# A change to a kernel

A Trainium2 kernel in raw Bass. Each change is traced through the code before it is run; then its result is given, and at the end why.

## The inputs

From the reference program:

~~~python
D_MODEL = 1024
BATCH = 1
SEQ = 1024
DEPTH = 1
MEM_LEN = 256
NORM_EPS = 1e-6
MLA_HEADS = 8
MLA_NOPE_DIM = 64
MLA_ROPE_DIM = 32
MLA_QK_DIM = MLA_NOPE_DIM + MLA_ROPE_DIM
MLA_V_DIM = 64
MLA_Q_RANK = 192
MLA_KV_RANK = 128
ROPE_BASE = 10000.0
Q_BLOCK = 128
HG_HEADS = 4
HG_KEY_DIM = 128
HG_VAL_DIM = 128
HG_CHUNK = 64
MLA_WIDTH = MLA_HEADS * MLA_V_DIM
HG_FWIDTH = HG_HEADS * HG_KEY_DIM
HG_WIDTH = HG_HEADS * HG_VAL_DIM
MIX_WIDTH = MLA_WIDTH + HG_WIDTH
IN_SIZES = (MLA_Q_RANK, MLA_KV_RANK, MLA_ROPE_DIM, HG_FWIDTH, HG_FWIDTH, HG_FWIDTH, HG_WIDTH, HG_WIDTH)
IN_WIDTH = sum(IN_SIZES)
X_HEADS = 4
X_HEAD_DIM = D_MODEL // X_HEADS
MOE_GROUPS = 8
MOE_PER_GROUP = 8
MOE_EXPERTS = MOE_GROUPS * MOE_PER_GROUP
MOE_TOP_K = 2
MOE_HIDDEN = 256
MOE_BLOCK = 128
_first_inputs = first_inputs
SSM_GROUP = 16
SSM_WIDTH = D_MODEL // 2
SSM_GROUPS = SSM_WIDTH // SSM_GROUP
SSM_STATE = 64
CONV_WIDTH = D_MODEL
CONV_K = 3
D_FF = 4 * D_MODEL
DT_MIN = 1e-3
DT_MAX = 1e-1
def setup_inputs(seed=0):
    out = dict(first_inputs(seed))
    for name, value in second_inputs(seed + 1).items():
        if name != "x":
            out[name + "_2"] = value
    return out
def setup_inputs(seed=0):
    import zlib
    import numpy as np
    out = dict(_drawn_inputs(seed))
    spreads = {}
    factors = {'norm_ffn': 8.0,
     'moe_w_group': 3.831,
     'moe_b_group': 8.0,
     'moe_w_expert': 4.103,
     'moe_b_expert': 8.0,
     'moe_w_gate': 3.809,
     'moe_w_up': 3.583,
     'moe_w_down': 3.585,
     'norm_mix_g_2': 59.373,
     'b_in_2': 59.419,
     'lam_re_2': 64.0,
     'lam_im_2': 64.0,
     'log_dt_2': 64.0,
     'ssm_b_re_2': 64.0,
     'ssm_b_im_2': 64.0,
     'ssm_c_re_2': 64.0,
     'ssm_c_im_2': 64.0,
     'ssm_d_2': 200.0,
     'w_glu_a_2': 3.276,
     'w_glu_b_2': 23.905,
     'conv_b_2': 200.0,
     'norm_mlp_g_2': 200.0,
     'norm_final_g_2': 22.885}
    for name, (base, spread) in spreads.items():
        noise = np.random.default_rng([zlib.crc32(name.encode()), seed]).standard_normal(out[name].shape)
        drawn = base * np.exp(spread * noise) if base else spread * noise
        out[name] = jnp.asarray(drawn.astype(out[name].dtype))
    for name, factor in factors.items():
        out[name] = (out[name] * factor).astype(out[name].dtype)
    return out
~~~

## The kernel

This version passes the check below. Parts that the changes do not touch are left out, as marked.

~~~python
import math
from contextlib import ExitStack
import numpy as np
import concourse.bass as bass
from concourse import mybir
P = 128
F32 = mybir.dt.float32
F32R = mybir.dt.float32r
BF16 = mybir.dt.bfloat16
I32 = mybir.dt.int32
ALU = mybir.AluOpType
ACT = mybir.ActivationFunctionType
AX = mybir.AxisListType.X
T = 1024
NT = T // P
D = 1024
KD = D // P
EPS = 1e-6
CH = 512
# ... lines 20 to 22 left out
HALF = ROPE // 2
ROPE_BASE = 10000.0
HH, HK = 4, 128
LEVELS = 7
# ... lines 27 to 29 left out
G, PG, E, EH = 8, 8, 64, 256
# ... lines 31 to 46 left out
    def __init__(self, eng, sem, tally):
        self.eng, self.sem, self.tally = eng, sem, tally
# ... lines 49 to 67 left out
    def hold_sem(self, name):
        return self.ctx.enter_context(self.nc.semaphore(name))
    def recycle(self, most=60):
        if len(self.live) > most:
            self.spent += self.live
            self.live = []
# ... lines 74 to 92 left out
    rows = a["x"][0].rearrange("(m p) d -> p m d", p=P)
    c.x_in = [c.hold_sem(f"x{m}_in") for m in range(NT)]
    c.gain_in = c.hold_sem("first_gain_in")
# ... lines 96 to 127 left out
def norm_transpose(c, name, src, dst, gain, tiles, keep=None):
# ... lines 129 to 131 left out
        junk = sbuf(ctx, nc, f"{name}_junk", [P, D])
        ssq = sbuf(ctx, nc, f"{name}_ssq", [P, tiles])
        rstd = sbuf(ctx, nc, f"{name}_rstd", [P, tiles])
        normed = sbuf(ctx, nc, f"{name}_normed", [P, 2, D])
        ps = psum(ctx, nc, f"{name}_ps", 4)
        squared, scale_ready, row_ready, turned, evacuated = [
            c.sem(f"{name}_{x}") for x in ("squared", "scale_ready", "row_ready", "turned", "evacuated")]
# ... lines 139 to 185 left out
def norm_split(c, name, src, dst, gain, tiles, room=None, loads=(), arrived=None, fetch=None,
               gain_in=None, ahead=None, first=None, stream=None, following=None, sums_of=None):
# ... lines 188 to 192 left out
    rows = lambda n: blocks[n][0][:, blocks[n][1]]
    part = lambda n, i: blocks[n][2][i][:, :, blocks[n][1] * P:(blocks[n][1] + 1) * P]
    with ExitStack() as ctx:
        ssq = sbuf(ctx, nc, f"{name}_ssq", [P, tiles])
        rstd = sbuf(ctx, nc, f"{name}_rstd", [P, tiles])
        if room is None:
            room = sbuf(ctx, nc, f"{name}_room", [P, 3 * D])[:]
        junk, normed = room[:, 2 * D:3 * D], room[:, 0:2 * D].rearrange("p (b d) -> p b d", b=2)
        ps = psum(ctx, nc, f"{name}_ps", 8)
        summed, rooted, inverted, row_ready, turned, high_ready, evacuated = [c.sem(f"{name}_{x}") for x in (
            "summed", "rooted", "inverted", "row_ready", "turned", "high_ready", "evacuated")]
# ... lines 204 to 207 left out
        sums = lambda m: ps[:, 2 * (m % 4):2 * (m % 4) + 2, :].rearrange("p b (k t) -> p (b k) t", t=P)
# ... lines 209 to 309 left out
    def __init__(self, w, rows, src, evacuate, engine, tokens=None, then=None, finish=None, after=0,
                 ready=None, tiles=None, places=None):
        self.tiles, self.places = tiles, places
        self.w, self.rows, self.evacuate, self.engine, self.then = w, rows, evacuate, engine, then
        self.src, self.nk, self.finish, self.after, self.ready = src, w.shape[1], finish, after, ready
        self.tokens = tokens or (lambda b: slice(b * P, (b + 1) * P))
class Stream:
    def __init__(self, c, ctx, name, kp=2, cuts=2, at=None):
        self.c, self.kp, self.cuts, self.started, self.precut = c, kp, cuts, 0, 0
        raw, cut = [P, 2, kp, CH], [P, cuts, 2, kp, CH]
# ... lines 320 to 328 left out
    def begin(self, sp, jobs):
        for s, (_, _, w) in enumerate(self.pieces(jobs)[:2]):
            self.load(sp, s, w)
        self.started = 2
# ... lines 333 to 335 left out
        raw, (high, _) = self.first_pieces(self.pieces(jobs)[0][2])
# ... lines 337 to 339 left out
        raw, (high, low) = self.first_pieces(self.pieces(jobs)[0][2])
        dve.wait_ge(ready, 1)
        self.c.nc.vector.tensor_tensor(low.bitcast(F32R), raw, high, ALU.subtract).then_inc(done, 1)
def project(c, name, stream, jobs, banks=8, source=None, source_at=0, side=None, following=None, fetch=None, tail=None,
            busy=(0, 0)):
# ... lines 345 to 347 left out
    n, started, before, precut = len(pieces), stream.started, list(c.arrivals), stream.precut
# ... lines 349 to 351 left out
    stream.started = stream.precut = 0
# ... lines 353 to 356 left out
        ps = psum(ctx, nc, f"{name}_ps", banks if side and side.banks else 8)
# ... lines 358 to 520 left out
        ps = psum(ctx, nc, f"{name}_ps", 8)
        turned, high_ready, emptied = [c.sem(f"{name}_{x}") for x in ("turned", "high_ready", "emptied")]
        sums = lambda n: ps[:, n % 8].rearrange("p (k t) -> p k t", t=P)
# ... lines 524 to 547 left out
        ps = psum(ctx, nc, f"{name}_ps", 8)
        turned = c.sem(f"{name}_turned")
        out = [c.sem(f"{name}_out{e}") for e in range(2)]
        def run(eng, copy, parity):
            for n in range(parity, len(items), 2):
                eng.wait_ge(turned, n + 1)
                evacuate(n, ps[:, n % 8], copy).then_inc(out[parity], 1)
# ... lines 555 to 587 left out
        scored, bias_ready, probs_ready, turned, mixed, stored = [
            c.sem(f"{name}_{x}") for x in
            ("scored", "bias_ready", "probs_ready", "turned", "mixed", "stored")]
# ... lines 591 to 692 left out
        scored, bias_ready, probs_ready, scaled, turned, mixed, stored = [
            c.sem(f"{name}_{x}") for x in
            ("scored", "bias_ready", "probs_ready", "scaled", "turned", "mixed", "stored")]
# ... lines 696 to 847 left out
def wide_norm(c, name, x, junk, ssq, width, gain, store=None):
# ... lines 849 to 916 left out
        ps = psum(ctx, nc, "hg_ps", 8)
# ... lines 918 to 921 left out
        merged, turned, copied, update, stepped, summed, evacuated = [per_slot(n) for n in (
            "merged", "turned", "copied", "update", "stepped", "summed", "evacuated")]
# ... lines 924 to 1110 left out
    banks, ps, piece = 0, None, 0
    def turn(self, steps, s, share):
        self.piece = 10 ** 6 if s is None else s
# ... lines 1114 to 1133 left out
    def __init__(self, c, name, x, dst, gain, gain_in, rows, junk, ssq, rstd):
        self.c, self.nc, self.x, self.dst, self.gain, self.gain_in = c, c.nc, x, dst, gain, gain_in
        self.rows, self.junk, self.ssq, self.rstd = rows, junk, ssq, rstd
        self.summed, self.rooted, self.inverted, self.row_ready, self.turned, self.high_ready, self.split = [
            c.hold_sem(f"{name}_rows_{n}") for n in (
                "summed", "rooted", "inverted", "row_ready", "turned", "high_ready", "split")]
    def row(self, m):
        return self.rows[m % len(self.rows)]
    def sums(self, m):
        ps, b = (self.tail_ps, 2 * m) if m < NT // 2 else (self.ps, 4 + 2 * (m % 2))
        return ps[:, b:b + 2].rearrange("p b (k t) -> p (b k) t", t=P)
    def part(self, m, i):
        return self.dst[i][:, :, m * P:(m + 1) * P]
    def root(self, act, m):
        self.nc.scalar.activation(self.junk, self.x[:, m].rearrange("p (a b) -> p a b", a=self.junk.shape[1]),
                                  ACT.Square, accum_out=self.ssq[:, m:m + 1]).then_inc(self.summed, 1)
        act.wait_ge(self.summed, m + 1)
        self.nc.scalar.activation(self.rstd[:, m:m + 1], self.ssq[:, m:m + 1], ACT.Sqrt, bias=self.c.eps[:, 0:1],
                                  scale=1.0 / D).then_inc(self.rooted, 1)
# ... lines 1153 to 1167 left out
    def high(self, act, m):
        act.wait_ge(self.turned, m + 1)
        self.nc.scalar.activation(self.part(m, 0).bitcast(F32R), self.sums(m), ACT.Copy).then_inc(self.high_ready, 1)
# ... lines 1171 to 1174 left out
    def beside_sums(self, act, added, before):
        for m in range(NT):
            act.wait_ge(added, before + m + 1)
            self.root(act, m)
            if m >= 5:
                self.high(act, m - 5)
        self.high(act, 3)
# ... lines 1182 to 1190 left out
    def turned_after(self, pe, added, before):
        for m in range(NT // 2):
            pe.wait_ge(added, before + 2 * m + 2)
            self.turn_row(pe, m)
    def last_stores(self, sp):
        pass
# ... lines 1197 to 1216 left out
        self.rstd, self.under = small[:, 0:2], small[:, 2]
        self.gain, self.other = gains
# ... lines 1219 to 1221 left out
        take = lambda i: room[:, i * half:(i + 1) * half].rearrange("p (m d) -> p m d", d=HALF)
        self.ang, self.t, self.tables = take(0), take(1), [take(2 + i) for i in range(4)]
        self.pos = room[:, 6 * half:6 * half + NT]
        self.junk = room[:, 7 * half:7 * half + QR + KVR + ROPE]
# ... lines 1226 to 1262 left out
        nc.scalar.activation(self.lb1, self.lb, ACT.Sigmoid, scale=-1.0).then_inc(self.bounded, 1)
# ... lines 1264 to 1318 left out
    at = [0]
    def take(n):
        at[0] += n
        return scratch[:, at[0] - n:at[0]]
# ... lines 1323 to 1341 left out
        turned, w_in, q_made, kv_made, tables_made = [c.sem(f"prep_{n}") for n in (
            "turned", "weights_in", "q_made", "kv_made", "tables_made")]
# ... lines 1344 to 1352 left out
        def bank(item, eng=None):
# ... lines 1354 to 1550 left out
def mix_first(c, a, x):
    nc = c.nc
    with ExitStack() as ctx:
        s = lambda n, shape, dt=F32: sbuf(ctx, nc, n, shape, dt)
        hT, high = twins(ctx, nc, "mix_hT", "mix_high", [P, KD, T])
# ... lines 1556 to 1565 left out
        lies = lambda n, shape, kb: nc.alloc_sbuf_tensor_at(n, shape, F32, offset=home + 1024 * kb)
        with ExitStack() as hg:
# ... lines 1568 to 1602 left out
            with low_:
                stream = Stream(c, low_, "mix_w", kp=1, cuts=3)
                low_.enter_context(nc.sbuf_tensor("mix_small", [P, (behind[0] - nc.sbuf_base) // 4], F32))
# ... lines 1606 to 1649 left out
            def fetch(sp):
                sp.dma_start(x[:], a["x"][0].rearrange("(m p) d -> p m d", p=P)).then_inc(back, 16)
                c.memory.fetch(sp)
# ... lines 1653 to 1656 left out
def add_jobs(c, src, w, x, back=None):
    nc = c.nc
    def add(i):
        at = slice(i * CH, (i + 1) * CH)
# ... lines 1661 to 1671 left out
        at = nc.sbuf_top - self.TOP
# ... lines 1673 to 1680 left out
        self.junk = nc.alloc_sbuf_tensor_at("x_mem_junk", [P, D], F32, offset=at - 4 * D)
        self.ssq = nc.alloc_sbuf_tensor_at("x_mem_ssq", [P, MEM // P], F32, offset=at - 4 * D - 32)
        self.rstd = nc.alloc_sbuf_tensor_at("x_mem_rstd", [P, MEM // P], F32, offset=at - 4 * D - 64)
        self.stream = Stream(c, None, "x_w", at=self.stream_at)
    def fetch(self, sp):
        a = self.a
        for t, src in ((self.mem[:], a["mem"][0].rearrange("(m p) d -> p m d", p=P)),
                       (self.gains[:, 0], a["norm_mem"].to_broadcast([P, D])),
                       (self.gains[:, 1], a["norm_cross"].to_broadcast([P, D]))):
            sp.dma_start(t, src).then_inc(self.fetched, 16)
class MemoryTurned(Side):
    def __init__(self, c, rows):
        self.c, self.nc, self.rows = c, c.nc, rows
        self.summed, self.rooted, self.inverted, self.row_ready, self.turned, self.high_ready, self.split = [
            c.sem(f"x_mem_{n}") for n in (
                "summed", "rooted", "inverted", "row_ready", "turned", "high_ready", "split")]
    def sums(self, m):
        return self.tail_ps[:, 2 * m:2 * m + 2].rearrange("p b (k t) -> p (b k) t", t=P)
# ... lines 1699 to 1732 left out
    def beside_sums(self, act, added, before):
        for m in range(MEM // P):
            act.wait_ge(self.turned, m + 1)
            self.nc.scalar.activation(self.part(m, 0).bitcast(F32R), self.sums(m), ACT.Copy).then_inc(
                self.high_ready, 1)
    def after_sum(self, dve, b):
        if b is None:
            for m in range(MEM // P):
                dve.wait_ge(self.high_ready, m + 1)
                self.nc.vector.tensor_tensor(self.part(m, 1).bitcast(F32R), self.sums(m), self.part(m, 0),
                                             ALU.subtract).then_inc(self.split, 1)
    def last_stores(self, sp):
        pass
# ... lines 1746 to 1759 left out
    def sums(self, m):
        return self.ps[:, 2 * (m % 3):2 * (m % 3) + 2].rearrange("p b (k t) -> p (b k) t", t=P)
# ... lines 1762 to 1798 left out
    def __init__(self, c, kv, q, ssq, q_ssq, squares, junk, gain, other):
        self.c, self.kv, self.q, self.ssq, self.q_ssq, self.gain, self.other = c, kv, q, ssq, q_ssq, gain, other
        self.squares, self.junk = squares, junk
        self.dve = self.act = None
        self.summed, self.rooted, self.q_summed = [c.hold_sem(f"x_k_{n}") for n in ("summed", "rooted", "q_summed")]
# ... lines 1804 to 2027 left out
        def fetch(sp):
            with nc.allow_non_contiguous_dma("small parameters"):
                for t, src in small:
                    sp.dma_start(t, src).then_inc(small_in, 16)
# ... lines 2032 to 2065 left out
    def beside_sums(self, act, added, before):
        for m in range(self.ROOTED):
            act.wait_ge(added, before + m + 1)
            self.root(act, m, self.rows[:, BUFS - 1])
    def after_sum(self, dve, b):
        if b in (2, 4):
            self.scale(dve, b // 2 - 1, self.rows[:, b // 2 - 1])
    def turned_after(self, pe, added, before):
        pass
    def gpsimd(self, pool):
        pass
    def last_stores(self, sp):
        with self.nc.allow_non_contiguous_dma("small parameters"):
            sp.dma_start(self.gain[:], self.a["norm_ffn"][0].rearrange("(p k) -> p k", p=P)).then_inc(
                self.gain_loaded, 16)
# ... lines 2081 to 2086 left out
def router(c, a, x, gain, w1, w2, slot_tok, slot_row, oend, weights, xn, early, following):
# ... lines 2088 to 2100 left out
    with ExitStack() as ctx:
# ... lines 2102 to 2116 left out
        prod, low, dst = [room[:, i * NT * E:(i + 1) * NT * E].rearrange("p (m e) -> p m e", e=E) for i in (0, 0, 1)]
# ... lines 2118 to 2124 left out
        both, ones, before = s("rt_both", [P, NT, E], BF16), s("rt_ones", [P, P], BF16), s("rt_before", [P, P], BF16)
# ... lines 2126 to 2129 left out
        loaded, turned, evacuated, made, taken, back, logits_ready = [
# ... lines 2131 to 2137 left out
        sums = lambda m: ps[:, 2 * (m % 2):2 * (m % 2) + 2, :].rearrange("p b (k t) -> p (b k) t", t=P)
# ... lines 2139 to 2141 left out
        def take(act, h):
            act.wait_ge(made, 4 * (h + 1))
            nc.scalar.activation(lgT[:, h * CH:(h + 1) * CH], ps_l[:NE, h], ACT.Copy).then_inc(taken, 1)
        blocks = following(base, list(c.live), (ps[:, 0:2], ps[:, 2:4], ps_b[:, 0:1], ps_l))
        with nc.Block() as block:
# ... lines 2147 to 2177 left out
            def _(act):
                def root(m):
                    if m >= BUF:
                        act.wait_ge(turned, m - BUF + 1)
                        act.wait_ge(kept[m % BUF], 16 * (m // BUF))
                    ahead_rows.root(act, m, row(m))
# ... lines 2184 to 2203 left out
                def scale(m):
                    ahead_rows.scale(dve, m, row(m))
# ... lines 2206 to 2365 left out
class Gathers:
    def __init__(self, c, name, sem, xn, slot_tok, depth, rows, itok):
        self.nc, self.xn, self.slot_tok, self.depth, self.rows, self.itok = c.nc, xn, slot_tok, depth, rows, itok
        self.gathered = [sem(f"{name}_gathered{b}") for b in range(depth)]
        self.cleared, self.indexed, self.gathers = [sem(f"{name}_{x}") for x in ("cleared", "indexed", "gathers")]
        self.rows_turned = None
    def gather(self, pool, n, b, column):
        nc, d = self.nc, self.depth
        if column is not None:
            source = self.slot_tok[:, bass.ds(column if isinstance(column, int) else pool.snap(column), 1)]
# ... lines 2376 to 2384 left out
class ExpertSteps:
    def __init__(self, c, ctx, name, a, xn, y, gain, slot_tok, slot_row, depth, small, parts, slots, weights, gathers, like=None, base=0, banks=None):
# ... lines 2387 to 2424 left out
    def scatter(self, pool, n, b, column, use):
        source = self.slot_row[:, bass.ds(column if isinstance(column, int) else pool.snap(column), 1)]
# ... lines 2427 to 2443 left out
    def up(self, pe, n, b, use):
# ... lines 2445 to 2515 left out
class ExpertBlocks:
    def __init__(self, c, a, xn, y, gain, slot_tok, slot_row, weights, gathers, oend, ov_expert, ov_count):
        self.c, self.nc, self.oend, self.ov_expert, self.ov_count = c, c.nc, oend, ov_expert, ov_count
        self.make = lambda base, banks: ExpertSteps(
            c, None, "moe", a, xn, y, gain, slot_tok, slot_row, BUFS, 1, 2, 3, weights, gathers, None, base, banks)
    def begin(self, base, routed, banks):
        self.routed = routed
        self.steps = self.make(base, banks)
        self.numbered = self.c.sem("moe_over_blocks_numbered")
        return self
# ... lines 2526 to 2582 left out
def moe_first(c, a, x):
    nc = c.nc
    xn = nc.dram_tensor("ffn_rows", [T, D], F32).ap()
# ... lines 2586 to 2648 left out
class ExpertSums:
    def __init__(self, c, x, places, residual, moved):
        self.c, self.nc, self.x, self.places, self.residual, self.moved = c, c.nc, x, places, residual, moved
        self.src = c.results.rearrange("(m p k) d -> p m k d", p=P, k=2)
        self.got = [c.sem(f"sum_rows{m}_in") for m in range(NT)]
        self.shared, self.first, self.added = [c.sem(f"sum_{n}") for n in ("shared", "first", "added")]
# ... lines 2655 to 2728 left out
class Spaces:
    def __init__(self, c, a, relaid, u, first, second, third, small, first_free):
# ... lines 2731 to 2745 left out
        take = lambda k: second[:, at + 16 * k:at + 16 * k + 16]
# ... lines 2747 to 2776 left out
    def fetch(self, sp):
        sp.wait_ge(self.c.relay, 16 * self.c.relays)
        sp.dma_start(self.craw.rearrange("p i t n -> p (i t n)"), self.relaid[:, S5_RAW:S5_RAW + 8 * P]).then_inc(self.craw_in, 16)
        sp.dma_start(self.raw, self.relaid[:, 0:S5_RAW]).then_inc(self.raw_in, 16)
# ... lines 2781 to 2799 left out
class Convolution(Side):
    def __init__(self, c, convolve, source, high, low):
        self.c, self.convolve, self.source, self.high, self.low = c, convolve, source, high, low
        self.high_ready, self.low_ready = c.hold_sem("conv_high_ready"), c.hold_sem("conv_low_ready")
        self.dve = self.act = None
# ... lines 2805 to 2830 left out
class Split(Side):
    def __init__(self, c, src, pair, first):
        self.c, self.src, self.pair, self.first = c, src, pair, first
        self.high_ready, self.low_ready = [c.hold_sem(f"m2_split_{n}") for n in (
            "high_ready", "low_ready")]
# ... lines 2836 to 2847 left out
class Gelu(Side):
    banks = 4
    def __init__(self, c, y, z, high, low):
        self.c, self.y, self.z, self.high, self.low = c, y, z, high, low
        self.dve = self.act = self.pe = None
        self.gelu_ready, self.made, self.high_ready = [c.hold_sem(f"z_{n}") for n in ("gelu_ready", "made", "high_ready")]
        self.took = c.hold_sem("z_taken")
# ... lines 2855 to 2868 left out
    def sums(self, n):
        return self.ps[:, n % 4].rearrange("p (k t) -> p k t", t=P)
# ... lines 2871 to 2914 left out
class Parameters(Side):
    def __init__(self, spaces):
        self.x = spaces
        self.dve = self.act = None
# ... lines 2919 to 3023 left out
class Recurrence(Side):
# ... lines 3025 to 3028 left out
    def __init__(self, spaces, parameters):
        self.x, self.parameters = spaces, parameters
        self.dve = self.act = self.pe = self.sp = None
        self.spent = 0.0
# ... lines 3033 to 3133 left out
    def scalar_steps(self, act):
        x, nc = self.x, self.x.nc
        def take(n, out, ps, ready):
            act.wait_ge(x.made, n + 1)
            nc.scalar.activation(out, ps, ACT.Copy).then_inc(ready, 1)
            act.wait_ge(ready, n % 8 + 1)
            act.sem_inc(x.took[n % 4], 1)
# ... lines 3141 to 3204 left out
    def vector_steps(self, dve):
# ... lines 3206 to 3212 left out
        dve.wait_ge(x.made, self.TURN_B + 8)
# ... lines 3214 to 3237 left out
        dve.wait_ge(x.made, self.TURN_U + 8)
# ... lines 3239 to 3243 left out
        for k in range(8):
# ... lines 3245 to 3247 left out
            dve.wait_ge(x.made, n + 1)
# ... lines 3249 to 3282 left out
        for k in range(8):
# ... lines 3284 to 3286 left out
            dve.wait_ge(x.made, n + 1)
# ... lines 3288 to 3291 left out
def mix_second(c, a, x):
# ... lines 3293 to 3296 left out
    with ExitStack() as ctx:
        s = lambda n, shape, dt=F32: sbuf(ctx, nc, n, shape, dt)
        base = nc.sbuf_base
        t1 = s("m2_t1", [P, KD, T])
        t2, t2_cut = twins(ctx, nc, "m2_t2", "m2_t2_cut", [P, KD, T])
        u, u_cut = twins(ctx, nc, "m2_u", "m2_u_cut", [P, SG, SJ, SC])
        residual = nc.dram_tensor("residual", [P, NT * D], F32).ap()
        gate = x[:].rearrange("p m d -> p (m d)").rearrange("p (k t) -> p k t", k=KD)
        c.recycle(0)
        moved = c.hold_sem("residual_moved")
        relaid = c.relaid
        with ExitStack() as early:
            s = lambda n, shape, dt=F32: sbuf(early, nc, n, shape, dt)
            high, glu = twins(early, nc, "m2_high", "m2_glu", [P, KD, T])
            pair = (high, s("m2_low", [P, KD, T]))
            stream = Stream(c, early, "m2_w")
# ... lines 3313 to 3340 left out
            input_job = [Job(columns(w_in[:, 0:SW], 0), True, pair, lambda b, ps: v.tensor_tensor(
# ... lines 3342 to 3363 left out
            def with_gate(j):
                def finish(b):
                    at = (slice(None), 4 * j + b // 2, half(b))
                    return v.tensor_tensor(glu[at], glu[at], gate[at], ALU.mult)
                return finish
            def mix_in(j):
                def evacuate(b, ps):
                    at = (slice(None), 4 * j + b // 2, half(b))
                    do(v.tensor_tensor(glu[at], ps, glu[at], ALU.mult))
                    return v.tensor_tensor(t1[at], t1[at], glu[at], ALU.add)
                return evacuate
# ... lines 3375 to 3381 stand in the diff
                     (laid[:].rearrange("p i k -> p (i k)"), relaid[:, S5_RAW + 8 * P:]),
                     (ubias[:].rearrange("p g c -> p (g c)"),
                      a["b_in_2"][0, 0:SW].unsqueeze(0).to_broadcast([P, SW]))]
            def keep_residual(sp):
                stream.begin(sp, input_job)
                s5.fetch(sp)
            places = [t.rearrange("p (k d) -> p k d", k=2) for part in (
                u[:].rearrange("p g j c -> p (g j c)"), room[:, 4 * D:8 * D]) for t in (
                part[:, 0:2 * D], part[:, 2 * D:4 * D])]
            norm_split(c, "m2_norm", x, pair, gain, NT, room[:, :3 * D], loads, fetch=keep_residual, ahead=s5,
                       stream=stream, following=input_job,
                       sums_of=ExpertSums(c, x, places, residual, moved))
            parameters = Parameters(s5)
# ... lines 3395 to 3409 stand in the diff
         (("22", False),), (("21", False),))
NEGATIVE = (3, 4, 5)
SUMS = (("S1", 0), ("S2", 0), ("S1", 1), ("S2", 1), ("S4", 0), ("S4", 1), ("S3", 0), ("S3", 1))
SUMS_AT = {1: SUMS[0:2], 2: SUMS[2:4], 3: SUMS[4:5], 4: SUMS[5:6], 6: SUMS[6:7], 7: SUMS[7:8]}
USES = {name: q for q, names in enumerate(PRODUCTS) for name in names[:2]}
FINAL = ("11", "12", "22", "21")
SLOTS = {"B11": (0, 1), "T1": (0, 2), "B21": (1, 1), "T2": (2, 3), "T4": (2, 4), "B22": (3, 1), "T3": (3, 2)}
# ... lines 3417 to 3428 stand in the diff
        self.a_high, self.a_low, self.w_high, self.w_low = [sem(n) for n in ("a_high", "a_low", "w_high", "w_low")]
        self.summed, self.products, self.added, self.copied, self.made = [sem(n) for n in (
            "summed", "products", "added", "copied", "made")]
        self.adds, self.copies = [], []
        adds = copies = 0
        for u, unit in enumerate(units):
            for q, takes in enumerate(TAKES):
                self.adds.append(adds)
# ... lines 3437 to 3440 left out
    def piece(self, g):
        return g // 14, g % 14 // 2, g % 2
    def at(self, u, q):
        return 7 * u + q
    def split(self, u, name, h):
# ... lines 3446 to 3448 left out
    def final_done(self, u, block, h):
        return 8 * sum(unit.up for unit in self.units[:u]) + 2 * FINAL.index(block) + h + 1
    def a_block(self, u, name, h):
        i, k = int(name[1]) - 1, int(name[2]) - 1
        return self.units[u].act[:, 4 * k + 2 * h:4 * k + 2 * h + 2, i * CH:(i + 1) * CH]
# ... lines 3454 to 3460 stand in the diff
        else:
            eng.wait_ge(self.more[slot][h], 16 * (MORE[slot] * u + times - 1))
    def a_part(self, g, i):
        return self.a_ring[:, g % RING, i]
    def w_part(self, g, i):
        return self.w_ring[:, g % RING, i]
    def c_block(self, u, block, tile):
        i, j = int(block[0]) - 1, int(block[1]) - 1
        if self.units[u].up:
            return self.units[u].dst[:, 4 * j + tile, i * CH:(i + 1) * CH]
        return self.units[u].dst[:, 4 * i + tile, j * CH:(j + 1) * CH]
    def block_of(self, u, name, h):
# ... lines 3473 to 3488 stand in the diff
        name = PRODUCTS[q][0]
        if g >= RING:
            act.wait_ge(self.products, 4 * (g - RING + 1))
        if name[0] == "A":
            self.act_ready(act, u, name, h)
# ... lines 3494 to 3498 left out
    def high_w(self, act, g):
        u, q, h = self.piece(g)
        name = PRODUCTS[q][1]
        if g >= RING:
            act.wait_ge(self.products, 4 * (g - RING + 1))
# ... lines 3504 to 3506 left out
    def low_a(self, dve, g):
# ... lines 3508 to 3513 left out
    def low_w(self, dve, g):
        u, q, h = self.piece(g)
        dve.wait_ge(self.w_high, g + 1)
        self.nc.vector.tensor_tensor(self.w_part(g, 1).bitcast(F32R), self.w_slot(PRODUCTS[q][1], h),
                                     self.w_part(g, 0), ALU.subtract).then_inc(self.w_low, 1)
    def sum(self, dve, u, name, h):
        nc, out = self.nc, self.a_sum(name, h)
        if name == "S1":
            self.act_ready(dve, u, "A22", h)
            self.act_ready(dve, u, "A21", h)
            if u:
                dve.wait_ge(self.a_low, self.split(u - 1, "S1", h))
            ins = nc.vector.tensor_tensor(out, self.a_block(u, "A22", h), self.a_block(u, "A21", h), ALU.subtract)
        elif name == "S2":
            if u:
                dve.wait_ge(self.a_low, self.split(u - 1, "S3", h))
# ... lines 3530 to 3532 left out
        elif name == "S4":
            dve.wait_ge(self.a_low, self.split(u, "S2", h))
            ins = nc.vector.scalar_tensor_tensor(out, self.a_block(u, "A12", h), -1.0, self.a_sum("S2", h),
                                                 ALU.mult, ALU.subtract)
        else:
            dve.wait_ge(self.a_low, self.split(u, "S4", h))
            ins = nc.vector.tensor_tensor(out, self.a_block(u, "A11", h), self.a_block(u, "A21", h), ALU.subtract)
        ins.then_inc(self.summed, 1)
    def take(self, eng, u, q, mine):
# ... lines 3542 to 3550 stand in the diff
                if mine == "scalar":
                    if len(TAKES[q]) > 1:
                        eng.wait_ge(self.added, adds + tile + 1)
                    nc.scalar.activation(at, ps, ACT.Copy, scale=-1.0 if q in NEGATIVE else 1.0).then_inc(
                        self.copied, 1)
                    continue
                if not first:
                    before = [n for n, t in enumerate(TAKES) if (block, True) in t][0]
                    if up:
                        eng.wait_ge(self.copied, self.copies[self.at(u, before)] + tile + 1)
                    else:
                        k = [b for b, f in TAKES[before]].index(block)
                        eng.wait_ge(self.added, self.adds[self.at(u, before)] + 4 * k + tile + 1)
                elif not up and u >= 2:
                    last = [n for n, t in enumerate(TAKES) if (block, False) in t][0]
                    eng.wait_ge(self.added, self.adds[self.at(u - 2, last)] + tile + 1)
                nc.vector.tensor_tensor(at, at, ps, ALU.subtract if q in NEGATIVE else ALU.add).then_inc(
                    self.added, 1)
    def square(self, dve, u, q):
        block = [b for b, first in TAKES[q] if not first][0]
        i, j = int(block[0]) - 1, int(block[1]) - 1
        for h in range(2):
            at = self.units[u].dst[:, 4 * j + 2 * h:4 * j + 2 * h + 2, i * CH:(i + 1) * CH]
            dve.wait_ge(self.added, self.adds[self.at(u, q)] + 2 * h + 2)
            self.nc.vector.scalar_tensor_tensor(at, at, 0.0, at, ALU.max, ALU.mult).then_inc(self.made, 1)
    def bank_free(self, pe, u, q, tile):
# ... lines 3577 to 3586 left out
        if n:
            pe.wait_ge(self.added, self.adds[self.at(u, q)] + 4 * (n - 1) + tile + 1)
# ... lines 3589 to 3601 left out
    def begin(self, sp):
        for name, slot in (("B22", 2), ("B11", 0), ("B21", 1)):
            for h in range(2):
                self.load(sp, 0, name, slot, h)
# ... lines 3606 to 3610 left out
    def run(self):
        c, nc, rows, final = self.c, self.nc, self.rows, self.final
        c.recycle()
        units, n = self.units, 14 * len(self.units)
        last = len(units) - 1
        with ExitStack() as ctx:
            self.ps = rows.ps = psum(ctx, nc, f"{self.name}_ps", 8)
            with nc.Block() as block:
                @block.sync
# ... lines 3620 to 3626 stand in the diff
                        for name, slot, was in (("B21", 1, "B21"), ("B11", 0, "T1"), ("B22", 3, "T3"), ("B22", 2, "T4")):
                            for h in range(2):
                                sp.wait_ge(self.w_low, self.split(u - 1, was, h))
                                self.load(sp, u, name, slot, h)
                    final.last_stores(sp, self.a_low, 14 * last)
                @block.gpsimd
                def _(pool):
                    c.clear()
                    for u in range(len(units)):
                        if u:
                            self.first_sums(pool, u)
                        for name, slot, was in (("B12", 0, "B11"), ("B21", 2, "T2"), ("B12", 3, "B22")):
                            for h in range(2):
                                pool.wait_ge(self.w_low, self.split(u, was, h))
# ... lines 3641 to 3743 stand in the diff
        self.gain, self.junk, self.ssq, self.rstd = gain, junk, ssq, rstd
        self.out = c.out[0].rearrange("(m p) d -> p m d", p=P)
        self.gain_in, self.summed, self.rooted, self.inverted, self.scaled = [c.sem(f"fin_{n}") for n in (
            "gain_in", "summed", "rooted", "inverted", "scaled")]
    def roots(self, act, tiles, added, before):
        nc, x, ssq, rstd = self.nc, self.x, self.ssq, self.rstd
        for m in tiles:
            act.wait_ge(added, before + m + 1)
            nc.scalar.activation(self.junk, x[:, m], ACT.Square, accum_out=ssq[:, m:m + 1]).then_inc(self.summed, 1)
# ... lines 3753 to 3755 left out
    def scale(self, dve, m):
        nc, x, rstd = self.nc, self.x, self.rstd
        if m == 0:
            dve.wait_ge(self.gain_in, 16)
# ... lines 3760 to 3764 left out
    def last_stores(self, sp, read, value):
# ... lines 3766 to 3779 left out
def program(nc, a, out, stages=("mix", "cross", "moe", "mix2")):
    with ExitStack() as ctx:
        c = Core(nc, ctx)
        c.out, c.stored = out, c.hold_sem("result_stored")
        c.relay = c.hold_sem("s5_parameters_laid_out")
        c.relaid = nc.dram_tensor("s5_laid_out", [P, S5_RAW + 8 * P + 9 * KD], F32).ap()
# ... lines 3786 to 3809 left out
~~~

## The check

Each version is built for the chip and then run in the instruction-level simulator with its race detector on. The run must end, and the outputs must be finite and agree with the reference within bounds. A version can fail by a data race, a semaphore race, a deadlock, NaN or inf, wrong values, a read of memory that it has not written, or a refusal by the build. The simulator fills memory that was never written with NaN and refuses most reads of bytes that still belong to an earlier tile.

## Change 1, to the kernel above

~~~diff
--- before.py
+++ after.py
@@ -3375,7 +3375,6 @@
             glu_jobs = [Job(columns(a["w_glu_b_2"][0], j), False, z_pair, gate_glu(j), "scalar",
                             finish=with_gate(j)) for j in range(2)]
             glu_jobs += [Job(columns(a["w_glu_a_2"][0], j), False, z_pair, mix_in(j), "vector") for j in range(2)]
-            out_jobs = add_jobs(c, pair, a["w_out_2"][0], x, (moved, 16 * NT + 16))
             room = t1[:].rearrange("p k t -> p (k t)")
             gain = room[:, 3 * D:4 * D]
             loads = [(gain, a["norm_mix_g_2"].to_broadcast([P, D])),
@@ -3395,15 +3394,11 @@
             project(c, "m2_u", stream, input_job, side=parameters, following=value_jobs, busy=(0, 9))
             project(c, "m2_cv", stream, value_jobs, banks=4, side=Recurrence(s5, parameters), following=gate_jobs)
             project(c, "m2_gates", stream, gate_jobs, side=conv, following=last_jobs)
+            c.recycle(0)
             project(c, "m2_last", stream, last_jobs, banks=4, side=Gelu(c, u[:], z, *z_pair), following=glu_jobs)
-            project(c, "m2_glu", stream, glu_jobs, side=Split(c, t1, pair, 6), following=out_jobs)
-            mlp_rows, begin_mlp = mlp_second(c, a, x, base)
-            def fetch_residual(sp):
-                sp.dma_start(x[:].rearrange("p m d -> p (m d)"), residual).then_inc(moved, 16)
-                begin_mlp(sp)
-            project(c, "m2_out", stream, out_jobs, source=t1, source_at=KD // 2, fetch=fetch_residual, tail=mlp_rows,
-                    busy=(0, 20))
-            mlp_rows.sevens.run()
+            sevens = out_and_mlp(c, a, x, t1, residual, moved, base)
+            project(c, "m2_glu", stream, glu_jobs, fetch=sevens.begin, tail=FirstPiece(sevens))
+            sevens.run()
 PRODUCTS = (("A11", "B11", 0, True), ("A12", "B21", 1, True), ("S2", "T2", 0, False), ("S4", "B22", 1, True),
             ("S1", "T1", 0, False), ("S3", "T3", 1, True), ("A22", "T4", 1, False))
 TAKES = ((("11", True),), (("11", False),), (("21", True),), (("12", True),), (("12", False), ("22", True)),
@@ -3417,12 +3412,12 @@
 MORE = (1, 0, 3, 1)
 RING = 3
 class Unit:
-    def __init__(self, act, w, dst, up):
-        self.act, self.w, self.dst, self.up = act, w, dst, up
+    def __init__(self, act, w, dst, up, made=None, back=None):
+        self.act, self.w, self.dst, self.up, self.made, self.back = act, w, dst, up, made, back
 class Sevens:
-    def __init__(self, c, name, units, raw, sums, a_ring, w_ring, rows, final):
+    def __init__(self, c, name, units, slots, sums, a_ring, w_ring, rows, final):
         self.c, self.nc, self.units, self.name, self.rows, self.final = c, c.nc, units, name, rows, final
-        self.raw, self.sums, self.a_ring, self.w_ring = raw, sums, a_ring, w_ring
+        self.slots, self.sums, self.a_ring, self.w_ring = slots, sums, a_ring, w_ring
         sem = lambda n: c.hold_sem(f"{name}_{n}")
         self.arrived = [[sem(f"slot{s}_half{h}_arrived") for h in range(2)] for s in range(4)]
         self.more = [[sem(f"slot{s}_half{h}_more") for h in range(2)] for s in range(4)]
@@ -3454,7 +3449,7 @@
     def a_sum(self, name, h):
         return self.sums[:, 0 if name == "S1" else 1, 2 * h:2 * h + 2]
     def w_slot(self, name, h):
-        return self.raw[:, SLOTS[name][0], 2 * h:2 * h + 2]
+        return self.slots[SLOTS[name][0]][:, 2 * h:2 * h + 2]
     def filled(self, eng, u, slot, h, times):
         if times == 1:
             eng.wait_ge(self.arrived[slot][h], 16 * (u + 1))
@@ -3473,16 +3468,16 @@
         i, k = int(name[2]) - 1, int(name[1]) - 1
         return self.units[u].w[:, 4 * k + 2 * h:4 * k + 2 * h + 2, i * CH:(i + 1) * CH]
     def load(self, sp, u, name, slot, h):
-        sp.dma_start(self.raw[:, slot, 2 * h:2 * h + 2], self.block_of(u, name, h)).then_inc(
+        sp.dma_start(self.slots[slot][:, 2 * h:2 * h + 2], self.block_of(u, name, h)).then_inc(
             self.arrived[slot][h], 16)
     def load_more(self, pool, u, name, slot, h):
-        pool.dma_start(self.raw[:, slot, 2 * h:2 * h + 2], self.block_of(u, name, h),
+        pool.dma_start(self.slots[slot][:, 2 * h:2 * h + 2], self.block_of(u, name, h),
                        accum_op=ALU.add).then_inc(self.more[slot][h], 16)
     def act_ready(self, eng, u, name, h):
-        if self.units[u].up:
-            if u == 0:
-                eng.wait_ge(self.rows.split, NT if name != "A11" and name != "A12" else NT // 2)
-        else:
+        made = self.units[u].made
+        if made == "rows":
+            eng.wait_ge(self.rows.split, NT if name not in ("A11", "A12") else NT // 2)
+        elif made == "hidden":
             eng.wait_ge(self.made, self.final_done(u - 1, name[1:], h))
     def high_a(self, act, g):
         u, q, h = self.piece(g)
@@ -3542,9 +3537,14 @@
         nc, up = self.nc, self.units[u].up
         adds, copies = self.adds[self.at(u, q)], self.copies[self.at(u, q)]
         g = 14 * u + 2 * q + 1
+        back = self.units[u].back
         for block, first in TAKES[q]:
             if (first and up) != (mine == "scalar"):
                 continue
+            if back and block in ("11", "21") and first:
+                eng.wait_ge(back[int(block[0]) - 1], 16)
+            if first and self.units[u].made == "rows" and block == "11":
+                eng.wait_ge(self.rows.turned, 6)
             for tile in range(4):
                 ps, at = self.ps[:, 4 * PRODUCTS[q][2] + tile], self.c_block(u, block, tile)
                 eng.wait_ge(self.products, 4 * g + tile + 1)
@@ -3620,7 +3620,7 @@
                 def _(sp):
                     for u in range(len(units)):
                         if u == 0:
-                            sp.wait_ge(rows.turned, NT)
+                            self.fetch(sp)
                             for h in range(2):
                                 self.load(sp, 0, "B22", 3, h)
                             continue
@@ -3641,103 +3641,129 @@
                                 self.load_more(pool, u, name, slot, h)
                 @block.scalar
                 def _(act):
+                    self.high_w(act, 1)
                     self.high_a(act, 1)
-                    self.high_w(act, 1)
                     for g in range(n):
+                        u, q, h = self.piece(g)
                         if g + 2 < n:
+                            self.high_w(act, g + 2)
+                            if g == 12:
+                                rows.high(act, 2)
+                                rows.high(act, 3)
                             self.high_a(act, g + 2)
-                            self.high_w(act, g + 2)
-                        for m in {0: (4, 5), 1: (6, 7)}.get(g, ()):
+                        if g == 10:
+                            for m in range(NT // 2):
+                                act.wait_ge(self.added, self.adds[self.at(0, 4)] + m + 1)
+                                rows.root(act, m)
+                        if g == 13:
+                            for m in range(NT // 2, NT):
+                                act.wait_ge(self.added, self.adds[self.at(0, 6)] + m - NT // 2 + 1)
+                                rows.root(act, m)
+                        for m in {11: (0, 1), 14: (4, 5), 15: (6, 7)}.get(g, ()):
                             rows.high(act, m)
-                        u, q, h = self.piece(g)
                         if h and units[u].up:
                             self.take(act, u, q, "scalar")
-                        if u == last and q == 4 and h:
+                        if u == last and q == 5 and h:
                             final.roots(act, range(NT // 2), self.added, self.adds[self.at(u, 4)])
                     final.roots(act, range(NT // 2, NT), self.added, self.adds[self.at(last, 6)] - NT // 2)
                 @block.vector
                 def _(dve):
-                    rows.scale(dve, 4)
+                    self.low_w(dve, 1)
                     self.low_a(dve, 1)
-                    self.low_w(dve, 1)
                     for g in range(n):
-                        if g == 0:
-                            rows.scale(dve, 5)
+                        u, q, h = self.piece(g)
+                        for m in {10: (0, 1), 11: (2,), 14: (4, 5)}.get(g, ()):
+                            rows.scale(dve, m)
+                        if g == 11:
+                            self.take(dve, u, q, "vector")
+                            rows.scale(dve, 3)
                         if g + 2 < n:
+                            self.low_w(dve, g + 2)
                             self.low_a(dve, g + 2)
-                            self.low_w(dve, g + 2)
-                        if g == 0:
+                        if g == 14:
                             rows.scale(dve, 6)
                             rows.scale(dve, 7)
-                        u, q, h = self.piece(g)
                         for name, half in SUMS_AT.get(2 * q + h, ()):
                             self.sum(dve, u, name, half)
-                        if h:
+                        if h and g != 11:
                             self.take(dve, u, q, "vector")
                             if units[u].up and any(not first for _, first in TAKES[q]):
                                 self.square(dve, u, q)
-                        if u == last and q == 5:
-                            for m in range(2 * h, 2 * h + 2):
+                        if u == last and q == 6 and h == 0:
+                            for m in range(NT // 2):
                                 final.scale(dve, m)
                     for m in range(NT // 2, NT):
                         final.scale(dve, m)
                 @block.tensor
                 def _(pe):
+                    turns = {(11, 1): 0, (11, 3): 1, (12, 1): 2, (12, 3): 3, (14, 1): 4, (14, 3): 5, (15, 1): 6, (15, 3): 7}
                     for g in range(n):
+                        pe.wait_ge(self.w_low, g + 1)
                         pe.wait_ge(self.a_low, g + 1)
-                        pe.wait_ge(self.w_low, g + 1)
-                        if g == 2:
+                        if g == 16:
                             pe.wait_ge(rows.split, NT)
                         for tile in range(4):
                             self.multiply(pe, g, tile)
-                            if tile in (1, 3) and g < 2:
-                                m = 4 + 2 * g + tile // 2
-                                if m >= 6:
+                            if (g, tile) in turns:
+                                m = turns[g, tile]
+                                if m >= 2:
                                     pe.wait_ge(rows.split, m - 1)
                                 rows.turn_row(pe, m)
 class RowsNormed(RowsTurned):
+    def sums(self, m):
+        b = 4 * (m // 4) + 2 * (m % 2)
+        return self.ps[:, b:b + 2].rearrange("p b (k t) -> p (b k) t", t=P)
     def high(self, act, m):
         act.wait_ge(self.turned, m + 1)
         self.nc.scalar.activation(self.dst[:, :, m * P:(m + 1) * P], self.sums(m), ACT.Copy).then_inc(self.split, 1)
+class FirstPiece:
+    def __init__(self, sevens):
+        self.sevens = sevens
     def gpsimd(self, pool):
         self.sevens.first_sums(pool, 0)
     def beside_sums(self, act, added, before):
         self.sevens.high_w(act, 0)
-        super().beside_sums(act, added, before)
+        act.wait_ge(added, before + 1)
         self.sevens.high_a(act, 0)
-    def after_sum(self, dve, b):
+    def after_sum(self, eng, b):
         if b is None:
-            self.scale(dve, 3)
-            self.sevens.low_w(dve, 0)
-            self.sevens.low_a(dve, 0)
-        elif 2 <= b < 5:
-            self.scale(dve, b - 2)
-def mlp_second(c, a, x, base):
+            self.sevens.low_w(eng, 0)
+            self.sevens.low_a(eng, 0)
+    def turned_after(self, pe, added, before):
+        pass
+    def last_stores(self, sp):
+        pass
+def out_and_mlp(c, a, x, t1, residual, moved, base):
     nc = c.nc
     lies = lambda n, shape, kb: nc.alloc_sbuf_tensor_at(n, shape, F32, offset=base + 1024 * kb)
-    normed, hidden = lies("mlp_normed", [P, KD, T], 0), lies("mlp_hidden", [P, KD, T], 96)
-    raw = lies("mlp_raw", [P, 5, 4, CH], 32)
-    w_ring, a_ring = lies("mlp_w_ring", [P, RING, 2, 2, CH], 72), lies("mlp_a_ring", [P, RING, 2, 2, CH], 144)
-    sums = lies("mlp_sums", [P, 2, 4, CH], 128)
-    spare = raw[:, 3:5].rearrange("p s k n -> p (s k n)")
-    gain, gain_in = spare[:, 3 * D:4 * D], c.hold_sem("mlp_gain_in")
+    hidden, normed = lies("mlp_hidden", [P, KD, T], 0), lies("mlp_normed", [P, KD, T], 72)
+    slots = [lies(f"mlp_raw{i}", [P, 4, CH], kb) for i, kb in enumerate((32, 40, 136, 64))]
+    w_ring, a_ring = lies("mlp_w_ring", [P, RING, 2, 2, CH], 112), lies("mlp_a_ring", [P, RING, 2, 2, CH], 144)
+    sums = lies("mlp_sums", [P, 2, 4, CH], 48)
+    staged = [lies(f"mlp_row{i}", [P, D], kb) for i, kb in enumerate((104, 108, 8))]
+    gain, gain_in = lies("mlp_gain", [P, D], 168), c.hold_sem("mlp_gain_in")
     small = nc.alloc_sbuf_tensor_at("mlp_small", [P, 4, NT], F32, offset=nc.sbuf_top - 16 * NT)
     ssq, rstd, fin_ssq, fin_rstd = [small[:, i] for i in range(4)]
     junk = normed[:, 4:8, 3 * T // 4:T]
-    rows = RowsNormed(c, "mlp", x, normed, gain, (gain_in, 16), [spare[:, i * D:(i + 1) * D] for i in range(3)],
-                      junk, ssq, rstd)
-    units = []
+    rows = RowsNormed(c, "mlp", x, normed, gain[:], (gain_in, 16), [t[:] for t in staged], junk, ssq, rstd)
+    halves_back = [c.hold_sem(f"residual_half{i}_back") for i in range(2)]
+    units = [Unit(t1, a["w_out_2"][0].rearrange("(k p) n -> p k n", p=P), x, False, back=halves_back)]
     for j in range(DFF // T):
         at = slice(j * T, (j + 1) * T)
-        units += [Unit(normed, a["w_ff1_2"][0, :, at].rearrange("(k p) n -> p k n", p=P), hidden, True),
-                  Unit(hidden, a["w_ff2_2"][0, at].rearrange("(k p) n -> p k n", p=P), x, False)]
+        units += [Unit(normed, a["w_ff1_2"][0, :, at].rearrange("(k p) n -> p k n", p=P), hidden, True, "rows"),
+                  Unit(hidden, a["w_ff2_2"][0, at].rearrange("(k p) n -> p k n", p=P), x, False, "hidden")]
     room = normed[:].rearrange("p k t -> p (k t)")
     final = FinalNorm(c, a, x, room[:, 0:D], room[:, D:2 * D], fin_ssq, fin_rstd)
-    rows.sevens = Sevens(c, "mlp", units, raw, sums, a_ring, w_ring, rows, final)
-    def begin(sp):
-        sp.dma_start(gain, a["norm_mlp_g_2"].to_broadcast([P, D])).then_inc(gain_in, 16)
-        rows.sevens.begin(sp)
-    return rows, begin
+    sevens = Sevens(c, "mlp", units, slots, sums, a_ring, w_ring, rows, final)
+    back = residual.rearrange("p (m d) -> p m d", d=D)
+    def fetch(sp):
+        sp.wait_ge(moved, 16 * NT)
+        for i in range(2):
+            at = slice(i * NT // 2, (i + 1) * NT // 2)
+            sp.dma_start(x[:, at], back[:, at]).then_inc(halves_back[i], 16)
+        sp.dma_start(gain[:], a["norm_mlp_g_2"].to_broadcast([P, D])).then_inc(gain_in, 16)
+    sevens.fetch = fetch
+    return sevens
 class FinalNorm:
     def __init__(self, c, a, x, gain, junk, ssq, rstd):
         self.c, self.nc, self.a, self.x = c, c.nc, a, x
~~~

### Trace

1. The hunks, in order.
 - `out_jobs` is removed.
 - `c.recycle(0)` is added before `m2_last`. `m2_glu` loses `Split` and `following`, and gains `fetch=sevens.begin` and `tail=FirstPiece(sevens)`. `m2_out` is gone.
 - `Unit` gains `made` and `back`. `Sevens` takes four separate `slots` in place of `raw`; `w_slot`, `load` and `load_more` follow. `act_ready` switches on `made`.
 - `take` gains waits on `back[...]` and on `rows.turned`.
 - sync calls `self.fetch`. scalar, vector and tensor move the row work to g = 10..16.
 - `RowsNormed.sums` is new: banks `4 * (m // 4) + 2 * (m % 2)`. `FirstPiece` is new.
 - `out_and_mlp` gives a new map: nine units, n = 126.

2. The map, in KiB from `base`:
 - `hidden` 0-32, slot 0 32-40, slot 1 40-48, `sums` 48-64, slot 3 64-72, `normed` 72-104.
 - rows 0 and 1 at 104 and 108, row 2 at 8-12, `w_ring` 112-136, slot 2 136-144, `a_ring` 144-168, `gain` 168-172.
 - Within this list only row 2 overlaps, with `hidden`.
 - The printed allocations give t1 0-32 and t2 32-64. u is 64-80, as its view is cut at `4*D`. `m2_high`/`m2_glu` is 80-112, `m2_low` 112-144, and the stream starts at 144.

3. Accesses that run during `m2_glu`.
 - `begin` loads slot 2 (136-144), slot 0 and slot 1 (32-48). `FirstPiece` writes `w_ring` part 0 (112-120) and `a_ring` part 0 (144-152).
 - Does any of these hit `z_pair`, which the glu jobs read? Its placement is left out. Slot 3 and `sums` (48-72) are touched only inside `run`, which fits a `z_pair` in 48-80, but nothing printed fixes it. The point stays open.
 - The gain and x loads are in `fetch`, called inside `run`'s block, so x is no longer the gate by then.

4. `high_a(act, 0)` now waits only `added >= before + 1`, not all eight sums.
 - Is A11 complete? `a_block(0, "A11", 0)` reads t1 tiles 0, 1, tokens 0-511. `mix_in(0)` writes tiles 0-3 and `mix_in(1)` tiles 4-7. The last job is j = 1, so tiles 0-3 are already final.
 - Are bytes 144-152 free? `raw` is [P,2,2,512] floats, 8 KiB, and `a_part(0, ·)` is 8 KiB. Only the cuts read `raw`, and a finished sum of the last job needs the last low cut. If `raw` comes first in the stream, as the tuple lists it, this closes. The allocation lines are left out.

5. The residual. `fetch` waits `moved >= 16 * NT` = 128, loads x[:, 0:4] and x[:, 4:8] on separate semaphores, each reaching 16. Block 11 (q0) waits `back[0]`, block 21 (q2) `back[1]`. Blocks 12 and 22 come later on the same DVE stream, which takes every block of a non-up unit. One DMA per semaphore means 16 is complete, as the Trainium skill's DMA page asks.

6. Counts with the new unit order (down, up, down, ...). `elif not up and u >= 2` uses u - 2: for u = 2 that is unit 0, also down. `final_done(1, ...)` sums the up units before unit 1, giving 0. `adds` and `copies` are built from `unit.up`. `last` = 8 is down, and `final.last_stores` uses 14*8 = 112, after all of unit 7's pieces. These agree.

7. Rows 0-3. Unit 0 finishes block 11 at q1 and block 12 in the first four adds of q4.
 - `rows.root(act, m)` at g = 10 waits `adds[at(0,4)] + m + 1`, which fits.
 - DVE g = 10: scale 0, 1. Act has issued pieces up to 12 before its roots, and DVE took q4 at g = 9, so no cycle forms.
 - DVE g = 11: scale 2, then the take of q5, then scale 3 into the place of row 0, which is freed by turn (11,1).
 - PE g = 11 needs piece 11 only (cut at DVE g = 9) and row_ready 1 and 2, which come from g = 10. It completes, so the take and scale 3 proceed.

8. Banks of rows 0-3: 0-1 and 2-3. q5 and q6 use banks 4-7, so the products do not meet them.
 - q4 used banks 0-3, and DVE reads each twice there (12, then 22). Root 0 waits only for the first 12 add. Could turn 0 overwrite bank 0 before the 22 take?
 - Turn 0 follows scale 0, which DVE issues after all eight takes and which depends on a reciprocal. ScalarE and VectorE queues are strict FIFO and the increment fires at completion, as the Trainium skill's PSUM page says. The takes precede scale 0's completion.
 - Rows 2 and 3 reuse the banks after `split` 1 and 2.

9. Unit 1's start.
 - Act g = 12: `high_w(14)`, highs 2 and 3, then `high_a(14)`, whose `act_ready` wants `split >= 4`. Highs 0 and 1 ran at g = 11 and turns 2 and 3 at PE g = 12 need rows 2 and 3 scaled at DVE g = 11. DVE g = 12 then cuts piece 14.
 - Had the highs followed `high_a(14)`, act would wait on itself; the order printed avoids that.
 - PE g = 14 writes banks 0-3 only after a_low 15, hence after high 3.

10. Rows 4-7. Block 21 finishes at q6 (DVE g = 13), 22 at q5.
 - Act g = 13 issues piece 15 first, then roots 4-7 with `adds[at(0,6)] + m - 3`. DVE g = 13 cuts 15 and takes q6.
 - DVE g = 14: scales 4 and 5 (places freed by turns 1 and 2), cuts 16, then scales 6 and 7, waiting turns 3 and 4. Turn 4 at (14,1) needs only scale 4 and `split >= 3`.
 - Act g = 14 issues 16 (A12, `split >= 4`) before highs 4 and 5; act g = 15 issues 17 before highs 6 and 7.
 - DVE g = 15 runs sum S1, waiting `split` 8; turns 6 and 7 at PE g = 15 need piece 15 and scales 6 and 7, all earlier. No cycle.
 - Turns use banks 4-7 while g = 14, 15 (q0) use 0-3. q1 at g = 16 enters bank 4 behind `pe.wait_ge(rows.split, NT)`.

11. Row 2's place at 8-12 KiB is t1 tile 2. The last reads of tiles 0-3 are S3 at `SUMS_AT` 6, 7, DVE g = 7; A22 reads tiles 4-7. Scale 2 writes at DVE g = 11, behind them. Row 5 shares it and is turned as the sixth, and `hidden`'s first write waits `rows.turned >= 6`. Act has done highs 6 and 7 before that take at g = 15, so the wait is met.

12. `junk` is `normed[:, 4:8, 768:1024]`, tokens of rows 6 and 7. Roots 4-7 at g = 13 write it while tokens 0-511 hold finished rows; highs 6 and 7 overwrite it at g = 15, later on the same engine and after `summed` waits. `root` reshapes x to [P,4,256], matching.

13. Semaphores. `recycle(0)` moves the live ones to `spent`; whether anything live is still in flight there (the precut for `last_jobs`) is in left-out lines. The `Gelu`, `conv`, `Sevens` and row semaphores are held. `fin_*` are ordinary, and `run` recycles only above 60; emptying the list before `m2_last` lowers that count.

14. Operands. `slots[s][:, 2h:2h+2]` is [P,2,CH], as before. `w_out_2` as `(k p) n` matches t1's tile order `4*j + b//2`. `FirstPiece` defines `gpsimd`, `beside_sums`, `after_sum`, `turned_after` and `last_stores`, the same five as another printed side. The extent grows 4 KiB, to 172.

15. Last unit: roots 0-3 at q5 wait on q4's adds and scales run at q6, h = 0; act has already issued piece g + 2, so neither engine starves the other.

16. Weighing: every printed wait closes, with no cycle in the g = 10..16 interleaving. The riskiest new access is row 2 and row 5 at 8 KiB under t1 and `hidden`, closed by `eng.wait_ge(self.rows.turned, 6)` and, for S3's read at g = 7, by the waits on `summed` (ScalarE) and then `a_high` (VectorE) that come before scale 2. Left open are the placement of `z_pair` against slots 0-2 and part 0 of `w_ring` and `a_ring`, the stream's layout, and what `recycle(0)` releases; a race there is the main alternative. The forecast is a pass.

Verdict before the run: it passes the check (chance of passing: 73 in 100).

### Result

The version passed the check. It also gave the right result on a Trainium2 chip.

## Why change 1 passed

A near version failed with a semaphore race:

~~~text
SemaphoreRace: DVE (I-18990) waits for semaphore $229 residual_moved >= 144, which can be met by SP (I-17675) (incremented it to 144) and also by SP (I-17676) (incremented it to 160): on hardware the wait may pass after either.
~~~

From that version to this one:

~~~diff
--- before.py
+++ after.py
@@ -3543,5 +3543,5 @@
                 continue
             if back and block in ("11", "21") and first:
-                eng.wait_ge(back[0], back[1] + 16 * int(block[0]))
+                eng.wait_ge(back[int(block[0]) - 1], 16)
             if first and self.units[u].made == "rows" and block == "11":
                 eng.wait_ge(self.rows.turned, 6)
@@ -3747,5 +3747,6 @@
     junk = normed[:, 4:8, 3 * T // 4:T]
     rows = RowsNormed(c, "mlp", x, normed, gain[:], (gain_in, 16), [t[:] for t in staged], junk, ssq, rstd)
-    units = [Unit(t1, a["w_out_2"][0].rearrange("(k p) n -> p k n", p=P), x, False, back=(moved, 16 * NT))]
+    halves_back = [c.hold_sem(f"residual_half{i}_back") for i in range(2)]
+    units = [Unit(t1, a["w_out_2"][0].rearrange("(k p) n -> p k n", p=P), x, False, back=halves_back)]
     for j in range(DFF // T):
         at = slice(j * T, (j + 1) * T)
@@ -3757,7 +3758,8 @@
     back = residual.rearrange("p (m d) -> p m d", d=D)
     def fetch(sp):
+        sp.wait_ge(moved, 16 * NT)
         for i in range(2):
             at = slice(i * NT // 2, (i + 1) * NT // 2)
-            sp.dma_start(x[:, at], back[:, at]).then_inc(moved, 16)
+            sp.dma_start(x[:, at], back[:, at]).then_inc(halves_back[i], 16)
         sp.dma_start(gain[:], a["norm_mlp_g_2"].to_broadcast([P, D])).then_inc(gain_in, 16)
     sevens.fetch = fetch
~~~

The change splits the residual's return into two DMAs so that unit 0 can start adding while the second half is still in flight. The near version broke here.

`fetch` loads `x[:, 0:4]` and `x[:, 4:8]`, each incrementing its own `halves_back[i]` by 16. `eng.wait_ge(back[int(block[0]) - 1], 16)` makes block 11 wait for the first half and block 21 for the second. Blocks 12 and 22 follow on the same DVE stream. `sp.wait_ge(moved, 16 * NT)` holds the loads until `moved` reaches 128.

The near version put both loads on `moved`, and its wait for block 11 was 128 + 16 = 144. The message names that wait and both SP increments, to 144 and to 160: it "can be met by" I-17675 and also by I-17676. Either DMA could bring the count to 144, so block 11 could add onto rows that had not landed.

The message gives the rule. The Trainium skill's DMA page supports it: with two DMAs in flight on one semaphore, the later one's engine completions can fill the earlier one's count, so each in-flight slot needs its own semaphore. The near version on a chip: not run.

The trace in hindsight. The forecast was right. Step 5 decided it: two semaphores, each reaching 16, and blocks 12 and 22 behind the waits of 11 and 21. Step 16 ranked the row at 8 KiB as riskiest; its closing lines hold too, but the near version broke at the residual instead.

Steps 3, 4 and 13 rested on left-out lines: the placement of `z_pair`, the stream's layout, and what `recycle(0)` releases. The simulator's pass settles that the checker found no race there; the chip run shows only a right result.

To carry over. When one load is split into several DMAs so that consumers can start on the first part, check that each part has its own semaphore, or that each later part's increment is ordered after the wait for the earlier part or after the increments which that wait counts. An intermediate value of a semaphore shared by DMAs in flight does not say which part landed.
